# A change to a kernel

A Trainium2 kernel in raw Bass. Each change is traced through the code before it is run; then its result is given, and at the end why.

## The inputs

From the reference program:

~~~python
D_MODEL = 1024
BATCH = 1
SEQ = 256
DEPTH = 1
DEC_BATCH = 8
DEC_SEQ = 1
PAST_LEN = 2048
PAGE_SIZE = 128
N_META = 16
CONV_WIDTH = 31
D_CONV = D_MODEL
N_RET_HEADS = 4
RET_DK = D_MODEL // N_RET_HEADS
RET_DV = 2 * RET_DK
D_QK = N_RET_HEADS * RET_DK
D_V = N_RET_HEADS * RET_DV
CHUNK = 128
ROPE_BASE = 10000.0
N_GROUPS = 4
EXPERTS_PER_GROUP = 4
N_EXPERTS = N_GROUPS * EXPERTS_PER_GROUP
TOP_K_INNER = 2
D_EXPERT = D_MODEL // 2
EPS = 1e-6
D_IN = 2 * D_CONV + 2 * D_QK + 2 * D_V + 2 * D_MODEL
kernel_name = 'hybrid_conv_retention_hmoe_step'
_drawn_inputs = setup_inputs
def setup_inputs(seed: int = 0) -> dict:
    key = jax.random.key(seed)
    ks = jax.random.split(key, 32)
    def nrm(k, shape, scale):
        return jax.random.normal(k, shape, jnp.float32) * scale
    L = DEPTH
    return {
        'x_prompt': nrm(ks[0], (BATCH, SEQ, D_MODEL), 1.0),
        'x_sample': nrm(ks[1], (DEC_BATCH, DEC_SEQ, D_MODEL), 1.0),
        'state_ret': nrm(ks[2], (L, DEC_BATCH, N_RET_HEADS, RET_DK, RET_DV), 0.5),
        'state_conv': nrm(ks[3], (L, DEC_BATCH, CONV_WIDTH - 1, D_CONV), 0.5),
        'meta_tokens': nrm(ks[4], (N_META, D_MODEL), 1.0),
        'norm_mix_g': 1.0 + nrm(ks[5], (L, D_MODEL), 0.02),
        'w_in': nrm(ks[6], (L, D_MODEL, D_IN), D_MODEL ** -0.5),
        'b_gates': nrm(ks[7], (L, 2 * D_MODEL), 0.02),
        'conv_w': nrm(ks[8], (L, CONV_WIDTH, D_CONV), CONV_WIDTH ** -0.5),
        'conv_b': nrm(ks[9], (L, D_CONV), 0.02),
        'conv_ln_g': 1.0 + nrm(ks[10], (L, D_CONV), 0.02),
        'conv_ln_b': nrm(ks[11], (L, D_CONV), 0.02),
        'w_conv_out': nrm(ks[12], (L, D_CONV, D_MODEL), D_CONV ** -0.5),
        'ret_gn_g': 1.0 + nrm(ks[13], (L, D_V), 0.02),
        'w_ret_out': nrm(ks[14], (L, D_V, D_MODEL), D_V ** -0.5),
        'w_o': nrm(ks[15], (L, D_MODEL, D_MODEL), D_MODEL ** -0.5),
        'norm_ffn_g': 1.0 + nrm(ks[16], (L, D_MODEL), 0.02),
        'w_coarse': nrm(ks[17], (L, D_MODEL, N_GROUPS), D_MODEL ** -0.5),
        'b_coarse': nrm(ks[18], (L, N_GROUPS), 0.01),
        'w_fine': nrm(ks[19], (L, D_MODEL, N_EXPERTS), D_MODEL ** -0.5),
        'b_fine': nrm(ks[20], (L, N_EXPERTS), 0.01),
        'w_gate_e': nrm(ks[21], (L, N_EXPERTS, D_MODEL, D_EXPERT), D_MODEL ** -0.5),
        'w_up_e': nrm(ks[22], (L, N_EXPERTS, D_MODEL, D_EXPERT), D_MODEL ** -0.5),
        'w_down_e': nrm(ks[23], (L, N_EXPERTS, D_EXPERT, D_MODEL), D_EXPERT ** -0.5),
        'norm_final_g': 1.0 + nrm(ks[24], (D_MODEL,), 0.02),
    }
def setup_inputs(seed=0):
    import zlib
    import numpy as np
    out = dict(_drawn_inputs(seed))
    spreads = {}
    factors = {'b_gates': 8.0,
     'conv_ln_g': 19.187,
     'conv_ln_b': 18.75,
     'ret_gn_g': 21.54,
     'b_coarse': 22.365,
     'b_fine': 31.529,
     'norm_final_g': 7.822,
     'norm_ffn_g': 5.113}
    for name, (base, spread) in spreads.items():
        noise = np.random.default_rng([zlib.crc32(name.encode()), seed]).standard_normal(out[name].shape)
        drawn = base * np.exp(spread * noise) if base else spread * noise
        out[name] = __import__('jax').numpy.asarray(drawn.astype(out[name].dtype))
    for name, factor in factors.items():
        out[name] = (out[name] * factor).astype(out[name].dtype)
    return out
~~~

## The kernel

This version passes the check below. Parts that the changes do not touch are left out, as marked.

~~~python
import concourse.bass as bass
from concourse import mybir
from contextlib import ExitStack
import numpy as np
D = 1024
KT = D // 128
SEQ, NMETA, NSAMP = 256, 16, 8
TP = NMETA + SEQ
T = TP + NSAMP
TOKENS = [(0, 128), (128, 128), (256, T - 256)]
NH, DK, DV = 4, 256, 512
ET = NH * DV // 128
# ... lines 13 to 15 left out
NE, NG, DE = 16, 4, 512
PAST = 2048
EPS = 1e-6
GAMMA = [1.0 - 2.0 ** (-5 - h) for h in range(NH)]
CAP = 128
ROUNDS = -(-T // CAP)
# ... lines 22 to 27 stand in the diff
                  ("norm_ffn", 8), ("norm_final", 8)):
    PAR[_name] = _n
    _n += _k
NPAR = _n
# ... lines 32 to 38 stand in the diff
MCON = {"before": 0, "ones": 128, "iota": 256}
# ... lines 40 to 46 left out
def constants():
    c = np.zeros((128, NCON), np.float32)
    def put(name, a):
        at, k = CON[name]
        c[:, at:at + k] = a
# ... lines 52 to 61 left out
    for tt, (t0, n) in enumerate(TOKENS):
        for p in range(min(n, TP - t0)):
            kd[p, tt] = [g ** (TP - 1 - t0 - p) for g in GAMMA]
    put("kdecay", kd.reshape(128, 3 * NH))
# ... lines 66 to 71 stand in the diff
for _s, _c in (("q", 8), ("k", 8), ("v", 16)):
    UNITS += [(_s, i) for i in range(_c)]
# ... lines 74 to 78 left out
NMIX = len(UNITS)
# ... lines 80 to 85 left out
PER_ROUND = 12 * NE
UNIT = {_u: _w for _w, _u in enumerate(UNITS)}
FIRST = {}
for _w, _u in enumerate(UNITS):
    FIRST.setdefault(_u[0], _w)
GLU, GRET = FIRST["glu_b"], FIRST["gret"]
EXTRA_END = GRET + 16
TILES = []
# ... lines 94 to 103 stand in the diff
        s, i = u
# ... lines 105 to 147 left out
    for tt in range(3):
# ... lines 149 to 184 left out
for _w, _u in enumerate(UNITS):
# ... lines 186 to 189 left out
    elif _u[2] not in LAST_OF[_u[0]]:
        _mid += 1
        UNIT_MID[_w] = _mid
    elif _u[0] == "d":
# ... lines 194 to 199 stand in the diff
    ctx = ExitStack()
    with ctx:
        def sb(name, shape, dt=f32):
            return ctx.enter_context(nc.sbuf_tensor(name, shape, dt))
# ... lines 204 to 214 left out
        def sem(name):
            return ctx.enter_context(nc.semaphore(name))
        con = sb("con", [128, NCON])
        par_rows = sb("par_rows", [NPAR, 128])
        par = sb("par", [128, NPAR])
# ... lines 220 to 225 left out
        raw = [sb(f"raw{i}", [128, 2048]) for i in range(WS)]
        w_hi = [sb(f"w_hi{i}", [128, 1024], f32r) for i in range(WS)]
# ... lines 228 to 234 stand in the diff
                for s in sets:
# ... lines 236 to 241 left out
                mx.enter_context(nc.sbuf_tensor(f"hold_{s[0][0]}", [128, most // 4], f32))
# ... lines 243 to 259 left out
            qm = mx.enter_context(nc.sbuf_tensor("qm", [128, KT, NSAMP, NSAMP], f32))
            utok = S_out
        with ExitStack() as me:
            def mt(name, shape, dt=f32):
                return me.enter_context(nc.sbuf_tensor(name, shape, dt))
            Y_hi = mt("Y_hi", [128, YS, D], f32r)
# ... lines 266 to 271 stand in the diff
            Gc = mt("Gc", [128, 2, 3, CAP])
            S_b = mt("S_b", [128, 2 * YS, T], f32r)
            cslot = mt("cslot", [128, NE])
# ... lines 275 to 282 left out
            comb = mt("comb", [128, 3, NE])
            member = mt("member", [128, 3, NE])
            pos = mt("pos", [128, 3, NE])
# ... lines 286 to 293 stand in the diff
            sq1 = me.enter_context(nc.sbuf_tensor("sq1", [128, KT, T], f32))
        with ExitStack() as me:
            y_tok = me.enter_context(nc.sbuf_tensor("y_tok", [128, 3, D], f32))
            sq2 = me.enter_context(nc.sbuf_tensor("sq2", [128, KT, T], f32))
            hfin = me.enter_context(nc.sbuf_tensor("hfin", [128, KT, T], f32))
        v_tok, k_tok, P, osb = R1["v_tok"], R1["k_tok"], R1["P"], R1["osb"]
# ... lines 300 to 305 left out
        conv, hf, S_ring, ln_sq = R4["conv"], R4["hf"], R5["S_ring"], R5["ln_sq"]
        qk, gsq, rot, tg, gstd = R6["qk"], R6["gsq"], R7["rot"], R7["tg"], R7["gstd"]
        banks = [ctx.enter_context(nc.psum_tensor(f"bank{i}", [128, 512], f32)) for i in range(8)]
        o_samp = banks[7]
        def cst(name):
            at, k = CON[name]
            return con[:, at:at + k]
        ident = cst("ident")
        mask = cst("mask").rearrange("p (h i) -> p h i", h=NH)
        kdecay = cst("kdecay").rearrange("p (t h) -> p t h", t=3)
        eps = cst("eps")
        x_in, con_in, par_in, sc_in, cw_in, wr_in = (sem(n) for n in ("x_in", "con_in", "par_in", "sc_in", "cw_in", "wr_in"))
        raw_in = [sem(f"raw_in{i}") for i in range(WS)]
        S_in = [sem(f"S_in{i}") for i in range(2)]
        S_stored = [sem(f"S_stored{i}") for i in range(2)]
        Sp_stored = [sem(f"Sp_stored{i}") for i in range(2)]
        rows_stored, y_stored = sem("rows_stored"), sem("y_stored")
        hi_ready, lo_ready, unit_mid = sem("hi_ready"), sem("lo_ready"), sem("unit_mid")
        tile_ready = sem("tile_ready")
        act_freed, dve_freed = sem("act_freed"), sem("dve_freed")
        act_chain, dve_chain = sem("act_chain"), sem("dve_chain")
        S_used, S_scaled, S_new = sem("S_used"), sem("S_scaled"), sem("S_new")
        sig_ready, sq_ready, h_ready, hhi_ready, hlo_ready = (sem(n) for n in ("sig_ready", "sq_ready", "h_ready", "hhi_ready", "hlo_ready"))
        qk_ready, qm_ready, oc_ready, osq_ready, std_ready = (sem(n) for n in ("qk_ready", "qm_ready", "oc_ready", "osq_ready", "std_ready"))
        y_ready, yhi_ready, ylo_ready = sem("y_ready"), sem("yhi_ready"), sem("ylo_ready")
        m_ready, mhi_ready, mlo_ready = sem("m_ready"), sem("mhi_ready"), sem("mlo_ready")
        cc_ready, csq_ready, cz_ready, chi_ready, clo_ready, csig_ready = (sem(n) for n in ("cc_ready", "csq_ready", "cz_ready", "chi_ready", "clo_ready", "csig_ready"))
        conv_step, osb_ready, rot_ready, x2_ready = sem("conv_step"), sem("osb_ready"), sem("rot_ready"), sem("x2_ready")
# ... lines 334 to 340 stand in the diff
        def seen(e, name):
            e.wait_ge(tile_ready, TILE[name][0] + 1)
        def evacuated(e, name):
            _, f, k = TILE[name]
            e.wait_ge(act_freed if f == "A" else dve_freed, k)
        def unit_used(e, w):
            if w in UNIT_MID:
                e.wait_ge(unit_mid, UNIT_MID[w])
            else:
                e.wait_ge(tile_ready, UNIT_TILE[w] + 1)
        def raw_view(w):
# ... lines 352 to 354 left out
            if w >= NMIX:
# ... lines 356 to 362 stand in the diff
            cols = {"q": 2048, "k": 3072, "v": 4096, "glu_a": 0, "glu_b": 1024, "gret": 6144, "gate_a": 8192, "gate_b": 9216}
            if s in cols:
                at = cols[s] + un[1] * 128
                return A["w_in"][0].rearrange("(k p) n -> p k n", p=128)[:, :, at:at + 256], 8
            if s == "ret":
                at = un[1] // 2 * 128
                return A["w_ret_out"][0].rearrange("(k p) n -> p k n", p=128)[:, :, at:at + 128], 16
            if s in ("cout", "wo"):
                at = un[1] * 128
# ... lines 372 to 375 left out
            at = un[2] // 2 * 512
            return A["w_down_e"][0, un[1]].rearrange("(k p) n -> p k n", p=128)[:, :, at:at + 512], 4
        def later_rounds(e, body):
# ... lines 379 to 383 left out
                e.nop()
# ... lines 385 to 397 stand in the diff
        block_1 = nc.Block()
        block = block_1.__enter__()
        @block.sync
        def _(sp):
# ... lines 402 to 408 left out
            def load_weights(c):
                if c >= WS:
                    sp.wait_ge(lo_ready, 2 * (c - WS) + 2)
                src, k = weights_of(c)
                sp.dma_start(raw[c % WS][:, :].rearrange("p (k n) -> p k n", k=k), src).then_inc(raw_in[c % WS], 16)
# ... lines 414 to 416 left out
            def more(r):
                for c in range((NMIX + r * PER_ROUND) // 2, (NMIX + (r + 1) * PER_ROUND) // 2):
                    load_weights(c)
# ... lines 420 to 432 stand in the diff
                pool.dma_start(sc_rows[:, r, :], A["state_conv"][0, 4 * r:4 * r + 4].rearrange("b t d -> (b t) d")).then_inc(sc_in, 16)
# ... lines 434 to 438 left out
            def load(s):
                h, b = s // 4, s % 4 * 2
                src = A["state_ret"][0, b:b + 2, h].rearrange("b (t p) e -> p b t e", p=128)
                for i in range(2):
                    pool.dma_start(S_ring[:, s % 2, i], src[:, i]).then_inc(S_in[s % 2], 16)
            def store(s):
                h, b = s // 4, s % 4 * 2
                dst = O["ret_sample"][0, b:b + 2, h].rearrange("b (t p) e -> p b t e", p=128)
                evacuated(pool, ("vb", s, 1))
                for i in range(2):
                    pool.dma_start(dst[:, i], S_ring[:, s % 2, i]).then_inc(S_stored[s % 2], 16)
            load(0)
            load(1)
            for s in range(16):
# ... lines 453 to 458 left out
                if s + 2 < 16:
                    pool.wait_ge(S_stored[s % 2], 32 * (s // 2 + 1))
# ... lines 461 to 466 stand in the diff
            pool.dma_start(O["conv_prompt"][0, 0], ut[0:PAD, :]).then_inc(rows_stored, 16)
            pool.dma_start(O["conv_sample"][0, :, CW - 2, :], ut[PAD:PAD + NSAMP, :]).then_inc(rows_stored, 16)
        @block.scalar
        def _(act):
            n = {"chain": 0}
            def link(ins):
                n["chain"] += 1
                ins.then_inc(act_chain, 1)
                act.wait_ge(act_chain, n["chain"])
            def hi(w):
                if w >= len(UNITS):
# ... lines 478 to 488 stand in the diff
                free(act.activation(xT[:, 0:4, t0:t0 + nt], src, ACT.Copy))
# ... lines 490 to 493 left out
            def norm_act(i, hsrc):
                seen(act, ("norm", i))
                if i == 0:
                    act.wait_ge(con_in, 16)
                ins = act.activation(rstd[:, :], bank(("norm", i))[:, 0:T], ACT.Sqrt, bias=eps)
                free(ins)
                if i < 2:
                    for k in range(2):
                        act.wait_ge(h_ready, 2 * i + k + 1)
                        act.activation(h_hi[:, 4 * k:4 * k + 4, :], hsrc[:, 4 * k:4 * k + 4, :], ACT.Copy).then_inc(hhi_ready, 1)
# ... lines 504 to 508 left out
            for w in range(NMIX):
                s, i = UNITS[w]
                hi(w + 2)
                if w > GRET and w <= GRET + 16:
                    f = w - 1 - GRET
                    act.wait_ge(y_ready, f + 1)
                    act.activation(on_hi[:, f, :], oT[:, f, :], ACT.Copy).then_inc(yhi_ready, 1)
                if w > FIRST["cout"] and w <= FIRST["cout"] + 8:
                    f = w - 1 - FIRST["cout"]
                    act.wait_ge(m_ready, f + 1)
                    act.activation(m_hi[:, f, :], yb[:, f, :], ACT.Copy).then_inc(mhi_ready, 1)
# ... lines 520 to 547 left out
                if s == "gate_b":
# ... lines 549 to 551 left out
                    act.activation(sg[:, i % 2, :], bank(("m", w))[:, 0:T], ACT.Sigmoid,
                                   bias=par[:, PAR["b_gates"] + 8 + i:PAR["b_gates"] + 9 + i]).then_inc(sig_ready, 1)
# ... lines 554 to 557 left out
                if 2 <= w < 6:
                    r, hf2 = (w - 2) // 2, w % 2
                    seen(act, ("sc", r, hf2))
                    free(act.activation(stT[:, 4 * hf2:4 * hf2 + 4, r * 120:(r + 1) * 120],
# ... lines 562 to 567 stand in the diff
                            nm = ("kt", k, 0 if tt < 2 else 1)
# ... lines 569 to 576 left out
                    if 1 <= k <= NH:
# ... lines 578 to 581 left out
                        for dt in range(2):
# ... lines 583 to 585 left out
                            free(act.activation(S_out[:, dt, :], bank(("S", h, dt))[:, :], ACT.Copy))
                    if k >= 4 and k % 4 == 0 and k <= 16:
                        h = k // 4 - 1
# ... lines 589 to 595 stand in the diff
                        free(act.activation(oT[:, 4 * h:4 * h + 4, TP:T],
                                            bank(("ot", h))[:, 0:32].rearrange("p (f n) -> p f n", f=4), ACT.Copy))
# ... lines 598 to 609 left out
                    if k in (20, 21):
                        q = k - 20
                        if q == 0:
                            act.wait_ge(Sp_stored[0], 16 * NH)
                            act.wait_ge(Sp_stored[1], 16 * NH)
                        seen(act, ("ut", q))
                        free(act.activation(utok[0:PAD + NSAMP, q, :], bank(("ut", q))[0:PAD + NSAMP, :], ACT.Copy))
                if GLU - 1 <= w < GRET - 1:
# ... lines 618 to 620 left out
                    act.activation(v, v, ACT.Copy, scale=GAMMA[s2 // 4]).then_inc(S_scaled, 1)
                if w == FIRST["cout"] - 4:
# ... lines 623 to 625 left out
                    act.activation(ln_sq[:, :, :], conv[:, :, :], ACT.Square).then_inc(csq_ready, 1)
# ... lines 627 to 629 left out
                if w == FIRST["cout"] - 2:
                    act.wait_ge(cz_ready, 1)
                    for f in range(KT):
                        g = par[:, PAR["ln_g"] + f:PAR["ln_g"] + f + 1]
                        b = par[:, PAR["ln_b"] + f:PAR["ln_b"] + f + 1]
                        act.activation(ln_sq[:, f, :], conv[:, f, :], ACT.Sigmoid, scale=g, bias=b).then_inc(csig_ready, 1)
                if w == FIRST["cout"] - 1:
                    for f in range(KT):
                        act.wait_ge(cz_ready, 2 + f)
                        act.activation(c_hi[:, f, :], conv[:, f, :], ACT.Copy).then_inc(chi_ready, 1)
# ... lines 640 to 643 left out
            free(act.activation(rstd[:, :], bank(("norm", 1))[:, 0:T], ACT.Sqrt, bias=eps))
# ... lines 645 to 650 stand in the diff
                    act.activation(h2t_hi[0:nt, tt, hf2 * 512:(hf2 + 1) * 512], bank(("ht", tt, hf2))[0:nt, :], ACT.Copy).then_inc(hthi_ready, 1)
# ... lines 652 to 655 left out
            def x_tiles(p, js, rd):
                for j in js:
                    seen(act, ("x", p, j, rd))
                    dst = (x_hi if j < 4 else x_lo)[p % 2]
                    src = bank(("x", p, j, rd))[:, :].rearrange("p (k e c) -> p e k c", k=2, e=2)
                    k = 2 * (j % 4)
# ... lines 662 to 678 stand in the diff
                            act.wait_ge(dve_freed, TILE[hg_before(e, rd)][2])
                        seen(act, ("hg", e, rd))
                        act.activation(sgm[:, e % 2, :], bank(("hg", e, rd))[:, :], ACT.Sigmoid).then_inc(sg2_ready, 1)
                    if e > 0:
# ... lines 683 to 685 left out
                        act.activation(aT_hi[:, :, :], bank(("tr", e - 1, rd))[:, :].rearrange("p (k c) -> p k c", k=4),
                                       ACT.Copy).then_inc(aThi_ready, 1)
                    if e < NE:
# ... lines 689 to 692 left out
                        act.activation(junk[:, :], b, ACT.Copy, accum_out=cslot[:, e:e + 1]).then_inc(cslot_ready, 1)
                        free(act.activation(S_b[:, e % (2 * YS), :], b, ACT.Sign))
# ... lines 695 to 709 stand in the diff
                                           scale=cslot[:, e - 1:e]).then_inc(yhi2_ready, 1)
            experts_act(0)
            dve_is_done(act)
# ... lines 713 to 719 stand in the diff
                dve.wait_ge(dve_chain, n["chain"])
            def free(ins):
                ins.then_inc(dve_freed, 1)
            def lo(w):
                if w >= len(UNITS):
                    return
                dve.wait_ge(hi_ready, w + 1)
                dve.tensor_tensor(part_view(w_lo, w), raw_view(w), part_view(w_hi, w).bitcast(f32), ALU.subtract).then_inc(lo_ready, 1)
# ... lines 728 to 731 left out
            def conv_steps(k):
                for _ in range(k):
                    c = n["conv"]
# ... lines 735 to 740 stand in the diff
                    if t == 0:
                        dve.tensor_scalar(out, src, w_t, par[:, PAR["conv_b"] + f:PAR["conv_b"] + f + 1],
                                          ALU.mult, ALU.add).then_inc(conv_step, 1)
                    else:
                        dve.wait_ge(conv_step, c - 1)
                        dve.scalar_tensor_tensor(out=out, in0=src, scalar=w_t, in1=out, op0=ALU.mult,
# ... lines 747 to 758 stand in the diff
                for f in range(KT):
                    g = par[:, PAR[name] + f:PAR[name] + f + 1]
                    ins = dve.scalar_tensor_tensor(out=dst[:, f, :], in0=xT[:, f, :], scalar=g, in1=rstd[:, :],
# ... lines 762 to 764 left out
                if True:
                    for k in range(2):
                        dve.wait_ge(hhi_ready, 2 * i + k + 1)
                        sl = slice(4 * k, 4 * k + 4)
                        dve.tensor_tensor(h_lo[:, sl, :], dst[:, sl, :], h_hi[:, sl, :].bitcast(f32), ALU.subtract).then_inc(hlo_ready, 1)
# ... lines 770 to 775 left out
            for w in range(NMIX):
# ... lines 777 to 786 left out
                if s in ("q", "k") and i % 2 == 1:
                    p = (0 if s == "q" else 4) + i // 2
                    dst = qT if s == "q" else kT
# ... lines 790 to 794 left out
                    dve.tensor_tensor(dst[:, i - 1, :], rot[:, 0, 0, :], rot[:, 1, 1, :], ALU.subtract)
                    dve.tensor_tensor(dst[:, i, :], rot[:, 1, 0, :], rot[:, 0, 1, :], ALU.add).then_inc(rot_ready, 1)
                if s == "glu_a":
# ... lines 798 to 803 stand in the diff
                    if i >= 1:
# ... lines 805 to 841 left out
                        last = dve.tensor_scalar(csamp[:, f, :], csamp[:, f, :], par[:, PAR["conv_b"] + f:PAR["conv_b"] + f + 1],
                                                 None, ALU.add)
                    link(last)
                if FIRST["v"] < w <= FIRST["v"] + 16:
# ... lines 846 to 848 left out
                    dve.tensor_copy(v_tok[:, 0:2, j * 128:(j + 1) * 128], b[:, 0:256].rearrange("p (t n) -> p t n", t=2))
# ... lines 850 to 860 stand in the diff
                if GLU <= w < EXTRA_END:
# ... lines 862 to 870 left out
                    if k < 16:
                        h = k // 4
                        dve.wait_ge(S_scaled, k + 1)
                        for j in range(2):
                            smp = 2 * (k % 4) + j
# ... lines 876 to 910 left out
                if w == FIRST["cout"] - 3:
# ... lines 912 to 915 left out
                    dve.tensor_tensor(conv[:, :, :], conv[:, :, :], rb, ALU.mult).then_inc(cz_ready, 1)
                    dve.wait_ge(cz_ready, 1)
                if w == FIRST["cout"] - 1:
                    for f in range(KT):
# ... lines 920 to 923 left out
                        dve.tensor_tensor(conv[:, f, :], conv[:, f, :], ln_sq[:, f, :], ALU.mult).then_inc(cz_ready, 1)
                    for f in range(KT):
                        dve.wait_ge(chi_ready, f + 1)
                        dve.tensor_tensor(c_lo[:, f, :], conv[:, f, :], c_hi[:, f, :].bitcast(f32), ALU.subtract).then_inc(clo_ready, 1)
# ... lines 928 to 945 left out
            rank = cst("rank").rearrange("p (a k) -> p a k", a=1).broadcast_to([128, 3, 4])
# ... lines 947 to 999 left out
            dve.wait_ge(mcon_in, 16)
# ... lines 1001 to 1016 left out
            def experts_dve(rd):
# ... lines 1018 to 1025 stand in the diff
                n_e = rd * NE
                for e in range(NE + 1):
                    if e < NE:
                        if e % 2 == 0 and e // 2 + 1 < NE // 2:
                            places(e // 2 + 1, rd)
# ... lines 1031 to 1038 stand in the diff
                        dve.wait_ge(sg2_ready, n_e + e + 1)
                        free(dve.tensor_tensor(t_f[:, e % 2, :], bank(("hg", e, rd))[:, :], sgm[:, e % 2, :], ALU.mult))
# ... lines 1041 to 1043 left out
                                               aT_hi[:, :, :].bitcast(f32), ALU.subtract))
                    if e % YS == 1 and e > YS:
# ... lines 1046 to 1053 stand in the diff
                        free(dve.tensor_tensor(t_f[:, e % 2, :], bank(("hu", e, rd))[:, :], t_f[:, e % 2, :], ALU.mult))
# ... lines 1055 to 1062 stand in the diff
                            free(dve.scalar_tensor_tensor(out=Y_lo[:, (e - 1) % YS, sl], in0=bank(("dn", e - 1, j, rd))[:, :],
                                                          scalar=cslot[:, e - 1:e], in1=Y_hi[:, (e - 1) % YS, sl].bitcast(f32),
                                                          op0=ALU.mult, op1=ALU.subtract))
                scattered(NE // YS - 1, rd)
            def scattered(q, rd):
                for f in range(KT):
                    seen(dve, ("y", q, f, rd))
                    if q or rd:
                        dve.wait_ge(dve_freed, TILE[("y", q - 1, f, rd) if q else ("y", NE // YS - 1, f, rd - 1)][2])
# ... lines 1072 to 1075 left out
        def _(pe):
            at = {"i": 0}
            def opened(name):
                i = TILE[name][0]
                assert i == at["i"], (name, TILES[at["i"]])
                at["i"] += 1
                if i >= BANKS:
                    evacuated(pe, TILES[i - BANKS][0])
                return banks[i % BANKS]
            def done(ins):
                ins.then_inc(tile_ready, 1)
            def passes(out, w, ks, x_hi, x_lo, k0=0, m=None, first=True, last=True):
                hi, lo = part_view(w_hi, w), part_view(w_lo, w)
                cols = slice(0, 128) if m is None else slice(m * 128, (m + 1) * 128)
                for k in range(ks):
                    for j, (a, b) in enumerate(((hi, x_hi), (hi, x_lo), (lo, x_hi))):
                        ins = pe.matmul(out, a[:, k, cols], b[:, k0 + k, :], start=first and k == 0 and j == 0,
# ... lines 1093 to 1101 stand in the diff
                    b = opened(("xt", tt, hf2))
                    for f in range(4):
# ... lines 1104 to 1109 stand in the diff
                    if f % 4 == 0:
# ... lines 1111 to 1114 left out
            def samp_o(s):
                h = s // 4
                evacuated(pe, ("vb", s, 1))
                if s % 4 == 0 and h >= 1:
                    pe.wait_ge(osb_ready, h)
# ... lines 1120 to 1127 stand in the diff
                if w == 0:
# ... lines 1129 to 1173 left out
                if GLU <= w < EXTRA_END:
# ... lines 1175 to 1196 left out
                    if 1 <= k <= NH:
# ... lines 1198 to 1200 left out
                        for et in range(4):
# ... lines 1202 to 1208 left out
                            done(ins)
# ... lines 1210 to 1218 stand in the diff
                        evacuated(pe, ("vt", 15))
                    if k < 16:
                        h = k // 4
# ... lines 1222 to 1229 stand in the diff
                        h = (k - 5) // 4
# ... lines 1231 to 1237 stand in the diff
                        evacuated(pe, ("ot", h))
                        b = opened(("gm", h))
# ... lines 1240 to 1287 left out
            pe.wait_ge(mcon_in, 16)
# ... lines 1289 to 1298 left out
            def gather(p, js, rd):
                pe.wait_ge(G_ready, rd * NE // 2 + p + 1)
                for j in js:
                    b = opened(("x", p, j, rd))
                    src = h2t_hi if j < 4 else h2t_lo
# ... lines 1304 to 1311 stand in the diff
                hi, lo = part_view(w_hi, w), part_view(w_lo, w)
# ... lines 1313 to 1373 left out
        with nc.Block() as block_2:
            fin_banks = {("yt", tt, hf2): 1 + 2 * tt + hf2 for tt in range(3) for hf2 in range(2)}
            @block_2.scalar
            def _(act):
# ... lines 1378 to 1380 left out
                act.activation(rstd[:, :], banks[0][:, 0:T], ACT.Sqrt, bias=eps).then_inc(fin_std, 1)
                for tt, (t0, nt) in enumerate(TOKENS):
                    act.wait_ge(fin_tile, 2 + 2 * tt)
                    act.activation(y_tok[0:nt, tt, 0:512], banks[fin_banks[("yt", tt, 0)]][0:nt, :], ACT.Copy).then_inc(fin_act, 1)
# ... lines 1385 to 1434 left out
def kernel(**inputs):
# ... lines 1436 to 1440 left out
    arrays, A, O = {}, {}, {}
    for name in _INS:
        a = _np.ascontiguousarray(inputs[name])
        arrays[f"in_{name}"] = a
        A[name] = nc.dram_tensor(f"in_{name}", a.shape, _mybir.dt.from_np(a.dtype), kind="ExternalInput").ap()
    c = constants()
    arrays["constants"] = c
    C = nc.dram_tensor("constants", c.shape, _mybir.dt.from_np(c.dtype), kind="ExternalInput").ap()
    for name, shape in _OUTS:
        O[name] = nc.dram_tensor(f"out_{name}", shape, _mybir.dt.float32, kind="ExternalOutput").ap()
# ... lines 1451 to 1456 left out
~~~

## The check

Each version is built for the chip and then run in the instruction-level simulator with its race detector on. The run must end, and the outputs must be finite and agree with the reference within bounds. A version can fail by a data race, a semaphore race, a deadlock, NaN or inf, wrong values, a read of memory that it has not written, or a refusal by the build. The simulator fills memory that was never written with NaN and refuses most reads of bytes that still belong to an earlier tile.

## Change 1, to the kernel above

~~~diff
--- before.py
+++ after.py
@@ -22,6 +22,8 @@
 YS = 4
 BANKS = 7
 WS = 3
+ES = 4
+LOOK = 3
 PAR = {}
 _n = 0
 for _name, _k in (("norm_mix", 8), ("b_gates", 16), ("conv_b", 8), ("ln_g", 8), ("ln_b", 8), ("gn_g", 16),
@@ -32,7 +34,7 @@
 CON = {}
 _n = 0
 for _name, _k in (("ident", 128), ("cos", T), ("sin", T), ("mask", NH * TP), ("kdecay", 3 * NH), ("mean_d", 128),
-                  ("mean_v", 128), ("eps", 1), ("rank", 4)):
+                  ("mean_v", 128), ("eps", 1), ("rank", 4), ("quads", NSAMP)):
     CON[_name] = (_n, _k)
     _n += _k
 NCON = _n
@@ -66,6 +68,7 @@
     put("mean_d", np.full((128, 128), 1.0 / D))
     put("mean_v", np.full((128, 128), 1.0 / DV))
     put("eps", np.full((128, 1), EPS))
+    put("quads", (np.arange(128)[:, None] % 32 == np.arange(NSAMP)[None, :]))
     put("rank", np.tile(np.arange(4, 0, -1), (128, 1)))
     return c
 UNITS = []
@@ -94,10 +97,10 @@
 UNIT_TILE = {}
 def _tiles():
     add = TILES.append
-    add((("par",), "D"))
     for tt in range(3):
         for hf in range(2):
             add((("xt", tt, hf), "D" if hf else "A"))
+    add((("par",), "D"))
     add((("norm", 0), "A"))
     for w in range(NMIX):
         u = UNITS[w]
@@ -194,6 +197,12 @@
         UNIT_TILE[_w] = TILE[("dn", _u[1], _u[2] // 2, _u[3])][0]
     else:
         UNIT_TILE[_w] = TILE[("h" + _u[0], _u[1], _u[3])][0]
+SLOT, BEFORE, _last = {}, {}, {}
+for _w in range(len(UNITS)):
+    SLOT[_w] = _w % WS if _w < NMIX else (_w - NMIX) % ES
+    if SLOT[_w] in _last:
+        BEFORE[_w] = _last[SLOT[_w]]
+    _last[SLOT[_w]] = _w
 def build(nc, A, C, C2, O):
     f32, f32r = mybir.dt.float32, mybir.dt.float32r
     ALU, ACT, AX = mybir.AluOpType, mybir.ActivationFunctionType, mybir.AxisListType
@@ -228,7 +237,7 @@
         w_lo = [sb(f"w_lo{i}", [128, 1024], f32r) for i in range(WS)]
         sg = sb("sg", [128, 2, T])
         rstd = sb("rstd", [128, T])
-        mixer = [("v_tok", [128, 3, NH * DV], f32), ("k_tok", [128, 2, 3, DK], f32), ("P", [128, 432], f32), ("osb", [NSAMP, DV], f32)]
+        mixer = [("v_tok", [128, 3, NH * DV], f32), ("k_tok", [128, 2, 3, DK], f32), ("P", [128, 432], f32), ("osb", [128, DV], f32)]
         with ExitStack() as mx:
             def mo(sets):
                 out, most = {}, 0
@@ -266,6 +275,8 @@
             Y_lo = mt("Y_lo", [128, YS, D], f32r)
             h2t_hi = mt("h2t_hi", [128, 3, D], f32r)
             h2t_lo = mt("h2t_lo", [128, 3, D], f32r)
+            w_hi.append(mt("w_hi3", [128, 1024], f32r))
+            w_lo.append(mt("w_lo3", [128, 1024], f32r))
             x_hi1 = mt("x_hi1", [128, 2, KT, CAP], f32r)
             x_lo1 = mt("x_lo1", [128, 2, KT, CAP], f32r)
             G = mt("G", [128, 3, 2, CAP], f32r)
@@ -286,8 +297,12 @@
             most = mt("most", [128, 2])
             most_i = mt("most_i", [128, 1], mybir.dt.int32)
             mcon = mt("mcon", [128, NMCON])
+            try:
+                for n_free in range(100, 60000, 50):
+                    with nc.sbuf_tensor(f"zz{n_free}", [128,n_free], f32): pass
+            except Exception: print("MOE FREE", n_free*4)
         with ExitStack() as me:
-            m_size, y_size, x_at = 2 * KT * T, 2 * YS * D, 2 * YS * D + 2 * 3 * D
+            m_size, y_size, x_at = 2 * KT * T, 2 * YS * D, 2 * YS * D + 2 * 3 * D + 2 * D
             me.enter_context(nc.sbuf_tensor("over_m", [128, m_size], f32))
             h2f = me.enter_context(nc.sbuf_tensor("h2f", [128, KT, T], f32))
             me.enter_context(nc.sbuf_tensor("to_x", [128, x_at - m_size - KT * T], f32))
@@ -334,7 +349,7 @@
         ex_ready, d_ready, member_ready, pos_ready, hthi_ready = (sem(n) for n in ("ex_ready", "d_ready", "member_ready", "pos_ready", "hthi_ready"))
         G_ready, Gc_ready, aThi_ready, yhi2_ready, ylo2_ready, sg2_ready, cslot_ready = (sem(n) for n in (
             "G_ready", "Gc_ready", "aThi_ready", "yhi2_ready", "ylo2_ready", "sg2_ready", "cslot_ready"))
-        mcon_in, act_done, dve_done = sem("mcon_in"), sem("act_done"), sem("dve_done")
+        mcon_in, zero_ready = sem("mcon_in"), sem("zero_ready")
         fin_sq, fin_std, fin_h, fin_tile, fin_act, fin_dve = (sem(n) for n in ("fin_sq", "fin_std", "fin_h", "fin_tile", "fin_act", "fin_dve"))
         def bank(name):
             return banks[TILE[name][0] % BANKS]
@@ -356,7 +371,7 @@
                 return r[:, m * 1024:(m + 1) * 1024].rearrange("p (k n) -> p k n", k=2)
             return r[:, :].rearrange("p (k n) -> p k n", k=8)[:, :, m * 128:(m + 1) * 128]
         def part_view(ring, w):
-            return ring[w % WS][:, :].rearrange("p (k n) -> p k n", k=2 if w >= NMIX else 8)
+            return ring[SLOT[w]][:, :].rearrange("p (k n) -> p k n", k=2 if w >= NMIX else 8)
         def weights_of(c):
             un = UNITS[2 * c]
             s = un[0]
@@ -385,13 +400,11 @@
             e.nop()
         def conv_quota(w):
             if GLU + 4 <= w < GRET:
+                return 15
+            if GRET <= w < GRET + 16:
+                return 2
+            if GRET + 16 <= w < FIRST["cout"] - 4:
                 return 6
-            if GRET <= w < GRET + 16:
-                return 3
-            if GRET + 16 <= w < GRET + 32:
-                return 5
-            if GRET + 32 <= w < FIRST["cout"] - 4:
-                return 12
             return 0
         def dve_is_done(e):
             e.wait_ge(pos_ready, 1)
@@ -420,13 +433,6 @@
             later_rounds(sp, more)
         @block.gpsimd
         def _(pool):
-            pool.dma_start(con[:, :], C).then_inc(con_in, 16)
-            at = 0
-            for name in ("norm_mix_g", "b_gates", "conv_b", "conv_ln_g", "conv_ln_b", "ret_gn_g", "norm_ffn_g"):
-                v = A[name][0].rearrange("(k p) -> k p", p=128)
-                pool.dma_start(par_rows[at:at + v.shape[0], :], v).then_inc(par_in, 16)
-                at += v.shape[0]
-            pool.dma_start(par_rows[at:at + 8, :], A["norm_final_g"].rearrange("(k p) -> k p", p=128)).then_inc(par_in, 16)
             pool.dma_start(cw_rows[:, :], A["conv_w"][0]).then_inc(cw_in, 16)
             sc = A["state_conv"][0].rearrange("(r b) t d -> (b t) r d", r=2)
             for r in range(2):
@@ -461,6 +467,9 @@
                     pool.wait_ge(S_used, s + 1)
                     load(s + 2)
             seen(pool, ("m", NMIX - 1))
+            evacuated(pool, ("m", NMIX - 1))
+            pool.memset(h2t_hi[:, 2, :], 0.0).then_inc(zero_ready, 1)
+            pool.memset(h2t_lo[:, 2, :], 0.0).then_inc(zero_ready, 1)
             pool.dma_start(mcon[:, :], C2).then_inc(mcon_in, 16)
             evacuated(pool, ("ut", 1))
             ut = utok[0:PAD + NSAMP, :, :].rearrange("p a b -> p (a b)")
@@ -478,11 +487,18 @@
                     return
                 if w % 2 == 0:
                     act.wait_ge(raw_in[(w // 2) % WS], 16 * (w // 2 // WS + 1))
-                if w >= WS:
-                    unit_used(act, w - WS)
+                if w in BEFORE:
+                    unit_used(act, BEFORE[w])
                 act.activation(part_view(w_hi, w), raw_view(w), ACT.Copy).then_inc(hi_ready, 1)
             def free(ins):
                 ins.then_inc(act_freed, 1)
+            act.dma_start(con[:, :], C).then_inc(con_in, 16)
+            at = 0
+            for name in ("norm_mix_g", "b_gates", "conv_b", "conv_ln_g", "conv_ln_b", "ret_gn_g", "norm_ffn_g"):
+                v = A[name][0].rearrange("(k p) -> k p", p=128)
+                act.dma_start(par_rows[at:at + v.shape[0], :], v).then_inc(par_in, 16)
+                at += v.shape[0]
+            act.dma_start(par_rows[at:at + 8, :], A["norm_final_g"].rearrange("(k p) -> k p", p=128)).then_inc(par_in, 16)
             for tt, (t0, nt) in enumerate(TOKENS):
                 seen(act, ("xt", tt, 0))
                 src = bank(("xt", tt, 0))[:, :].rearrange("p (f n) -> p f n", f=4)[:, :, 0:nt]
@@ -562,6 +578,8 @@
                                         bank(("sc", r, hf2))[:, 0:480].rearrange("p (f n) -> p f n", f=4), ACT.Copy))
                 if GLU <= w < EXTRA_END:
                     k = w - GLU
+                    if k == 0:
+                        act.wait_ge(qm_ready, 1)
                     if k < NH:
                         for tt in range(3):
                             nt = min(128, TP - TOKENS[tt][0])
@@ -589,7 +607,9 @@
                         act.wait_ge(S_used, 4 * h + 4)
                         if h >= 1:
                             seen(act, ("ot", h - 1))
-                        act.activation(osb[:, :], o_samp[0:NSAMP, :], ACT.Copy).then_inc(osb_ready, 1)
+                        for q in range(4):
+                            ins = act.activation(osb[32 * q:32 * q + NSAMP, :], o_samp[32 * q:32 * q + NSAMP, :], ACT.Copy)
+                        ins.then_inc(osb_ready, 1)
                     if k >= 5 and (k - 5) % 4 == 0 and k <= 17:
                         h = (k - 5) // 4
                         seen(act, ("ot", h))
@@ -645,6 +665,7 @@
             act.wait_ge(wr_in, 64)
             seen(act, ("logit",))
             free(act.activation(lgT[:, :], bank(("logit",))[0:20, 0:T], ACT.Identity, bias=br[:, 0:1]))
+            act.wait_ge(zero_ready, 2)
             for tt, (t0, nt) in enumerate(TOKENS):
                 for hf2 in range(2):
                     seen(act, ("ht", tt, hf2))
@@ -662,17 +683,16 @@
                     free(act.activation(dst[:, :, k:k + 2, :], src, ACT.Copy))
             def experts_act(rd):
                 base = NMIX + rd * PER_ROUND
-                if rd:
-                    hi(base)
-                    hi(base + 1)
+                for i in range(0 if rd else 2, LOOK):
+                    hi(base + i)
                 x_tiles(0, range(8), rd)
                 w = base
                 n_e = rd * NE
                 for e in range(NE + 1):
                     if e < NE:
                         for _ in range(4):
-                            if w + 2 < base + PER_ROUND:
-                                hi(w + 2)
+                            if w + LOOK < base + PER_ROUND:
+                                hi(w + LOOK)
                             w += 1
                         g = n_e + e
                         if e >= 2 or rd:
@@ -695,15 +715,15 @@
                         if e // 2 + 1 < NE // 2:
                             x_tiles(e // 2 + 1, range(4 * (e % 2), 4 * (e % 2) + 4), rd)
                         for _ in range(4):
-                            if w + 2 < base + PER_ROUND:
-                                hi(w + 2)
+                            if w + LOOK < base + PER_ROUND:
+                                hi(w + LOOK)
                             w += 1
                     if e > 0:
                         act.wait_ge(cslot_ready, n_e + e)
                         for j in range(2):
                             for _ in range(2):
-                                if w + 2 < base + PER_ROUND:
-                                    hi(w + 2)
+                                if w + LOOK < base + PER_ROUND:
+                                    hi(w + LOOK)
                                 w += 1
                             seen(act, ("dn", e - 1, j, rd))
                             act.activation(Y_hi[:, (e - 1) % YS, j * 512:(j + 1) * 512], bank(("dn", e - 1, j, rd))[:, :], ACT.Copy,
@@ -713,7 +733,7 @@
             later_rounds(act, experts_act)
         @block.vector
         def _(dve):
-            n = {"chain": 0, "conv": 0, "lo": 0}
+            n = {"chain": 0, "conv": 0, "u": -1}
             def link(ins):
                 n["chain"] += 1
                 ins.then_inc(dve_chain, 1)
@@ -735,6 +755,8 @@
                     if c >= len(convs):
                         return
                     f, t = convs[c]
+                    if f > n["u"]:
+                        return
                     n["conv"] += 1
                     w_t = cw[:, f, t:t + 1]
                     out, src = conv[:, f, 0:TP], u[:, f, t:t + TP]
@@ -747,12 +769,12 @@
                                                  op1=ALU.add).then_inc(conv_step, 1)
             dve.memset(u[:, :, 0:PAD], 0.0)
             dve.memset(lg[:, :, :], 0.0) if False else None
-            seen(dve, ("par",))
-            free(dve.tensor_copy(par[:, :], bank(("par",))[:, 0:NPAR]))
             for tt, (t0, nt) in enumerate(TOKENS):
                 seen(dve, ("xt", tt, 1))
                 src = bank(("xt", tt, 1))[:, :].rearrange("p (f n) -> p f n", f=4)[:, :, 0:nt]
                 free(dve.tensor_copy(xT[:, 4:8, t0:t0 + nt], src))
+            seen(dve, ("par",))
+            free(dve.tensor_copy(par[:, :], bank(("par",))[:, 0:NPAR]))
             def norm_dve(i, name, dst):
                 evacuated(dve, ("norm", i))
                 link(dve.reciprocal(rstd[:, :], rstd[:, :]))
@@ -798,6 +820,7 @@
                     evacuated(dve, ("m", w - 2))
                     seen(dve, ("m", w))
                     free(dve.tensor_tensor(u[:, i, PAD:UW], bank(("m", w))[:, 0:T], sg[:, i % 2, :], ALU.mult))
+                    n["u"] = 2 * (i // 2) - 1 if i % 2 == 0 else i
                 if s == "gret":
                     seen(dve, ("m", w))
                     dve.wait_ge(sig_ready, i + 1)
@@ -850,11 +873,10 @@
                     free(dve.tensor_copy(v_tok[0:24, 2, j * 128:(j + 1) * 128], b[0:24, 256:384]))
                 if w == FIRST["v"]:
                     dve.wait_ge(rot_ready, 8)
-                    for b in range(NSAMP):
-                        dst = qm[:, :, b, :]
-                        idb = ident[:, 0:1].broadcast_to([128, 1]) if False else None
-                    dve.memset(qm[:, :, :, :], 0.0)
-                    link(dve.memset(rstd[:, 0:1], 0.0))
+                    dve.memset(v_tok[:, 2, :], 0.0)
+                    dve.memset(k_tok[:, :, 2, :], 0.0)
+                    dve.memset(osb[:, :], 0.0)
+                    link(dve.memset(qm[:, :, :, :], 0.0))
                     for b in range(NSAMP):
                         last = dve.tensor_copy(qm[:, :, b, b:b + 1], qT[:, :, TP + b:TP + b + 1])
                     last.then_inc(qm_ready, 1)
@@ -1018,8 +1040,8 @@
                 base = NMIX + rd * PER_ROUND
                 if rd:
                     link(dve.tensor_scalar(pv, pv, -float(CAP), None, ALU.add))
-                    lo(base)
-                    lo(base + 1)
+                for i in range(0 if rd else 2, LOOK):
+                    lo(base + i)
                 places(0, rd)
                 weighted(0, rd)
                 w = base
@@ -1031,8 +1053,8 @@
                         if e + 1 < NE:
                             weighted(e + 1, rd)
                         for _ in range(4):
-                            if w + 2 < base + PER_ROUND:
-                                lo(w + 2)
+                            if w + LOOK < base + PER_ROUND:
+                                lo(w + LOOK)
                             w += 1
                         if e >= 2 or rd:
                             seen(dve, ("tr", (e - 2) % NE, rd if e >= 2 else rd - 1))
@@ -1046,8 +1068,8 @@
                         scattered(e // YS - 1, rd)
                     if e < NE:
                         for _ in range(4):
-                            if w + 2 < base + PER_ROUND:
-                                lo(w + 2)
+                            if w + LOOK < base + PER_ROUND:
+                                lo(w + LOOK)
                             w += 1
                         seen(dve, ("hu", e, rd))
                         dve.wait_ge(dve_freed, TILE[("hg", e, rd)][2])
@@ -1055,8 +1077,8 @@
                     if e > 0:
                         for j in range(2):
                             for _ in range(2):
-                                if w + 2 < base + PER_ROUND:
-                                    lo(w + 2)
+                                if w + LOOK < base + PER_ROUND:
+                                    lo(w + LOOK)
                                 w += 1
                             dve.wait_ge(yhi2_ready, 2 * (n_e + e - 1) + j + 1)
                             sl = slice(j * 512, (j + 1) * 512)
@@ -1093,9 +1115,6 @@
                                         stop=last and k == ks - 1 and j == 2)
                 return ins
             pe.wait_ge(con_in, 16)
-            pe.wait_ge(par_in, 128)
-            b = opened(("par",))
-            done(pe.transpose(b[:, 0:NPAR], par_rows[:, :], ident[0:NPAR, 0:NPAR]))
             pe.wait_ge(x_in, 80)
             for tt, (t0, nt) in enumerate(TOKENS):
                 for hf2 in range(2):
@@ -1104,6 +1123,9 @@
                         col = (4 * hf2 + f) * 128
                         ins = pe.transpose(b[:, f * 128:f * 128 + nt], x_tok[0:nt, tt, col:col + 128], ident[0:nt, 0:nt])
                     done(ins)
+            pe.wait_ge(par_in, 128)
+            b = opened(("par",))
+            done(pe.transpose(b[:, 0:NPAR], par_rows[:, :], ident[0:NPAR, 0:NPAR]))
             def norm_pe(i, sq):
                 b = opened(("norm", i))
                 for f in range(KT):
@@ -1120,8 +1142,9 @@
                 for j in range(2):
                     smp = 2 * (s % 4) + j
                     for dt in range(2):
-                        ins = pe.matmul(o_samp[0:NSAMP, :], qm[:, 2 * h + dt, smp, :], S_ring[:, s % 2, j, dt, :],
-                                        start=smp == 0 and dt == 0, stop=smp == NSAMP - 1 and dt == 1)
+                        q = 32 * (2 * j + dt)
+                        ins = pe.matmul(o_samp[q:q + NSAMP, :], qm[:, 2 * h + dt, smp, :], S_ring[:, s % 2, j, dt, :],
+                                        start=s % 4 == 0, stop=s % 4 == 3)
                 ins.then_inc(S_used, 1)
             for w in range(NMIX):
                 s, i = UNITS[w]
@@ -1210,9 +1233,9 @@
                         evacuated(pe, ("kt", h, 1))
                         for dt in range(2):
                             b = opened(("S", h, dt))
-                            for tt, nt in enumerate((128, 128, 16)):
-                                ins = pe.matmul(b[:, :], k_tok[0:nt, h % 2, tt, dt * 128:(dt + 1) * 128],
-                                                v_tok[0:nt, tt, h * DV:(h + 1) * DV], start=tt == 0, stop=tt == 2)
+                            for tt in range(3):
+                                ins = pe.matmul(b[:, :], k_tok[:, h % 2, tt, dt * 128:(dt + 1) * 128],
+                                                v_tok[:, tt, h * DV:(h + 1) * DV], start=tt == 0, stop=tt == 2)
                             done(ins)
                     if k == 0:
                         pe.wait_ge(qm_ready, 1)
@@ -1222,8 +1245,8 @@
                         for j in range(2):
                             smp = 2 * (k % 4) + j
                             b = opened(("vb", k, j))
-                            done(pe.matmul(b[:, :], ident[0:24, 16 + smp:17 + smp].broadcast_to([24, 128]),
-                                           v_tok[0:24, 2, h * DV:(h + 1) * DV], start=True, stop=True))
+                            done(pe.matmul(b[:, :], ident[:, 16 + smp:17 + smp].broadcast_to([128, 128]),
+                                           v_tok[:, 2, h * DV:(h + 1) * DV], start=True, stop=True))
                     if 1 <= k <= 16:
                         samp_o(k - 1)
                     if k >= 5 and (k - 5) % 4 == 0 and k <= 17:
@@ -1231,7 +1254,8 @@
                         pe.wait_ge(osb_ready, h + 1)
                         b = opened(("ot", h))
                         for et in range(4):
-                            ins = pe.transpose(b[:, et * 8:et * 8 + 8], osb[:, et * 128:(et + 1) * 128], ident[0:8, 0:8])
+                            ins = pe.matmul(b[:, et * 8:et * 8 + 8], osb[:, et * 128:(et + 1) * 128], cst("quads"),
+                                            start=True, stop=True)
                         done(ins)
                     if k >= 6 and (k - 6) % 4 == 0 and k <= 18:
                         h = (k - 6) // 4
@@ -1304,8 +1328,8 @@
                     for k in range(2):
                         f = 2 * (j % 4) + k
                         for tt, (_, nt) in enumerate(TOKENS):
-                            ins = pe.matmul(b[:, k * 256:(k + 1) * 256], src[0:nt, tt, f * 128:(f + 1) * 128],
-                                            G[0:nt, tt, :, :].rearrange("p e c -> p (e c)"), start=tt == 0, stop=tt == 2)
+                            ins = pe.matmul(b[:, k * 256:(k + 1) * 256], src[:, tt, f * 128:(f + 1) * 128],
+                                            G[:, tt, :, :].rearrange("p e c -> p (e c)"), start=tt == 0, stop=tt == 2)
                     done(ins)
             def stream(out, w, k0, xh, xl, n_k):
                 pe.wait_ge(lo_ready, w + 1)
~~~

### Trace

1. Hunks in order.
 - ES, LOOK constants. CON gains "quads". `par` tile moves behind the six `xt` tiles.
 - SLOT/BEFORE replace the `w % WS` slot rule.
 - osb goes to 128 partitions. w_hi[3]/w_lo[3] come from MoE space, a free-space print is added, and x_at grows by 2*D.
 - act_done and dve_done go; zero_ready comes.
 - conv_quota changes, with guard n["u"].
 - Constant and par DMAs move from gpsimd to ACT. Pool memsets h2t_hi/lo[:,2,:].
 - osb copies become four quadrants; ACT waits qm_ready.
 - Lookahead 2 becomes 3 on ACT and DVE.
 - DVE memsets v_tok[:,2], k_tok[:,:,2], osb.
 - PE: o_samp in four quadrants; S, vb, ot and gather matmuls go to K=128.

2. `par` order. TILES indices: xt 0..5, par 6, norm 7. PE opens xt, then par, then norm; `assert i == at["i"]` agrees. norm uses bank 0 and waits for xt(0,0), which ACT frees. DVE frees xt(tt,1) three times, then par, the same D order. PE waits par_in 128 = 8 DMAs x 16, the full total. ACT issues these before its first `seen`, so nothing blocks them. DVE reads par only after `link(dve.reciprocal(...))`, a later DVE operation whose completion is awaited. Closed.

3. Slots. The printed units give q 8, k 8, v 16, glu 16, gret 16, gates 16, ret 16, cout 8, wo 8, so NMIX = 112. Unit 111 has slot 0, 110 slot 2, 109 slot 1. Unit 112 takes slot 0, so BEFORE[112] = 111, one unit later than the old rule's 109. ACT issues hi(112) at w = 110. Can it hang? PE unit 111 needs lo(111), which DVE issues at w = 109 from hi(111), also issued by ACT at w = 109. Its bank needs the tile seven earlier, m 104, which DVE frees at w = 104 if wo tiles are DVE's, as pool's wait on ("m", NMIX - 1) suggests. ACT's last m_hi copy comes at w = FIRST["cout"]+8 = 104. So PE reaches 111 while ACT waits. hi(113) waits for 109. No cycle in the printed lines.

4. Lookahead. Old hi(w+2) waited for unit w-1 with three slots; new hi(w+3) waits for (w+3)-4 = w-1. At w = base+3, hi(base+6) waits for base+2, as hi(base+5) did. Round 0 start: hi(114), slot 2, BEFORE 110. hi(115), slot 3, has no BEFORE. Later round: 192 % 4 = 0, so hi(base+2) waits for base-2. The final trip is bounded by `w + LOOK < base + PER_ROUND`. raw: unit 118 needs pair 59, whose load waits lo_ready 2*56+2 = 114, met by lo(112), lo(113). DVE follows the same sequence after hi_ready. Closed.

5. Does slot 3 overwrite live bytes? w_hi3 begins at 8192+6144 = 14336 floats and w_lo3 ends at 16384 = x_at. sq1 starts at x_at, again over x_hi1; h2f occupies 4480..6720. First write hi(115) comes after norm 1, the logits and the ht tiles, which follow all PE mixer work. Which mixer tensors lay there, and the wait on rows_stored, are in left-out lines.

6. Pool memsets of h2t tile 2 follow `evacuated(pool, ("m", NMIX - 1))`. That orders DVE and PE mixer work before them. ACT waits `zero_ready, 2` before its h2t_hi copies; DVE's h2t_lo depends on hthi_ready. utok's store is issued after the memset; whether utok lies under h2t is not printed. The Trainium skill (SBUF page) lets GpSimd write SBUF; no page rules on memset of f32r.

7. Gather with K=128: rows 24..127 of tile 2 in h2t are zero. Are rows of G there written? G's writer is left out. The router works on [128, 3, 4] shapes, as the rank broadcast shows, so full rows are likely; a finite G times zero adds nothing. Not provable from print.

8. v_tok and k_tok. The memsets stand at w = FIRST["v"] = 16; v_tok rows 0:24 are copied for w > 16, later on DVE. `link(dve.memset(qm...))` waits after all four memsets, then qm_ready is incremented. ACT waits qm_ready at GLU before k_tok and osb. PE waits evacuated("kt",h,1) and, at k == 0, qm_ready. S with K=128: v rows 16..23 meet zero k rows; rows 24..127 are zero both sides. vb: ident column 16+smp selects one row among finite ones. Right values.

9. o_samp. q = 32*(2j+dt): j,dt = 0,0 → 0; 0,1 → 32; 1,0 → 64; 1,1 → 96. Within one head s%4 = 0 starts each quadrant once; s%4 = 1, 2, 3 accumulate. Does the start at q=32 clear q=0's bits? The Trainium skill's PSUM page says first_mm clears the bank only in the quadrants written, and groups in different quadrants are independent. The TensorE page allows output start partitions 0/32/64/96. So each quadrant holds a partial sum.

10. osb. ACT waits S_used 4h+4, copies 8 rows per quadrant, and increments on the fourth; ACT is a strict FIFO. PE waits osb_ready h before the next head. `quads` has p%32 == n for n < 8, so the matmul sums four rows 32q+n; the other rows were memset. lhsT [128,128], rhs [128,8], out [128,8] in disjoint columns: legal, and a start clears bits, not data. ACT reuses osb only after ("ot", h-1).

11. Conv. There are 8*31 = 248 steps. GLU+4..GRET: 12*15 = 180; then 16*2 = 32 gives 212; then 28 trips (64..91) of 6, enough. The wait `c - 1` makes step c follow c-2, so channels alternate in pairs of 62 steps. By GLU+7, 60 are issued while n["u"] becomes 3; at GLU+8 steps 62.. use f = 2, 3. At GLU+12 step 124 needs f = 4, 5, set at GLU+11. At step 61 the wait for 60 steps covers older DVE writes, if conv_steps follows the u write; its call is left out.

12. Space and names. w3 adds 8 KiB in MoE; the total cannot be formed. The print loop catches its own exception and frees each tensor. act_done and dve_done appear in no printed line; left-out lines cannot be checked.

13. Weighing. No printed line gives a certain fault. Open risks, most serious first: G's unseen rows, the f32r memset, space, utok under the memset. The riskiest new access is the four-quadrant accumulation in bank 7, closed by `start=s % 4 == 0` with the per-quadrant clear. The forecast is a pass.

Verdict before the run: it passes the check (chance of passing: 70 in 100).

### Result

The version was refused by the build.

~~~text
AssertionError: memset: ap has dtype dt.float32r, which MEMSET cannot write (the compiler back end fails NEFF generation with NCC_IXCG864, an ISA check); memset a float32 bitcast of the access pattern instead, ap.bitcast(dt.float32), which fills it with the constant's float32 bits (a float32r matmul truncates the low 12 mantissa bits of whatever the tile holds)
  line 1478, in kernel: build(nc, A, C, C2, O)
  line 434, in build: @block.gpsimd
  line 471, in _: pool.memset(h2t_hi[:, 2, :], 0.0).then_inc(zero_ready, 1)
~~~

## Trying a fix

Steps 6 and 13 left the memset of f32r as an open risk; the build now settles it. The message names MEMSET with dtype float32r at line 471, `pool.memset(h2t_hi[:, 2, :], 0.0)`, which the change added; line 434 is the decorator and 1478 the call of `build`. `h2t_hi` and `h2t_lo` are both allocated as `f32r`, so the next line, on `h2t_lo`, has the same slip and was only hidden because the build stopped first. The gather now reads all 128 rows of tile 2, so the zeros must stay. A repair can write the same bytes through a float32 view, as the message advises. Retyping the tiles would change the matmul operands. The other added memsets need no view: `v_tok`, `k_tok` and `osb` are declared `f32`.

~~~diff
--- before.py
+++ after.py
@@ -469,6 +469,6 @@
             seen(pool, ("m", NMIX - 1))
             evacuated(pool, ("m", NMIX - 1))
-            pool.memset(h2t_hi[:, 2, :], 0.0).then_inc(zero_ready, 1)
-            pool.memset(h2t_lo[:, 2, :], 0.0).then_inc(zero_ready, 1)
+            pool.memset(h2t_hi[:, 2, :].bitcast(f32), 0.0).then_inc(zero_ready, 1)
+            pool.memset(h2t_lo[:, 2, :].bitcast(f32), 0.0).then_inc(zero_ready, 1)
             pool.dma_start(mcon[:, :], C2).then_inc(mcon_in, 16)
             evacuated(pool, ("ut", 1))
~~~

Both memsets now write float32 zeros, whose bits are also the float32r zero, over the same bytes. The kernel already uses `.bitcast(f32)` on slices of f32r tiles. Count and order of `zero_ready` stay as they were. The patch brings no new space or wait. What the refusal may have hidden remains: rows 24 to 127 of `G` in tile 2, the bytes under `h2t` while `utok` is still to be stored, and the new slot's place. A pass is more likely than not. Chance of passing: 68 in 100.

The patched version passed the check.

The run confirms that the build accepts both memsets through a float32 view and that the outputs agree with the reference; the patched version was not run on a chip. The patch cures the fault and gives up no overlap and no part of the change. The view on `h2t_lo` was never tried apart from the one on `h2t_hi`. The risks that the forecast left open, `G`'s rows among them, did not show in this run.

## Why change 1 failed

The deciding rule comes from the message alone: MEMSET takes its dtype from the access pattern, and slicing with `[:, 2, :]` leaves the declared dtype alone. Before the change no memset of these tiles was needed, because the gather read only `src[0:nt, tt, ...]`. The value 0.0 has the same all-zero bits in either reading, so the truncation of mantissa bits changes nothing.

On a chip. The build refuses this version, so no program exists and nothing reaches a chip.

The trace in hindsight. Step 6 went wrong. It checked the order around the memsets and the engine's access to SBUF, then left the operand's dtype unchecked, and step 13 listed "the f32r memset" as an open risk under a forecast of a pass. The declaration with `f32r` is printed, so the dtype itself was settled. The new memset on `osb`, declared f32, gives no precedent for an f32r target. The printed code also reads f32r tiles elementwise through `.bitcast(f32)`, as in `Y_hi[:, (e - 1) % YS, sl].bitcast(f32)`, a hint but not the rule. Someone who knew MEMSET's dtype rule needed only the declaration and the new line.

Step 13's "No printed line gives a certain fault" is therefore false. Its named riskiest access, the four-quadrant accumulation, stands unchanged in the patched version.

Step 3 holds two smaller slips that did not decide the result. Unit 111 is two units later than the old rule's 109, not one, and the printed `UNITS` lines give only the q, k and v counts, so the other counts are inferred.

To carry over. When a change adds a memset on a tile declared float32r, check the dtype of the access pattern itself: the build refuses a memset whose access pattern is float32r, and a float32 bitcast of that pattern is the cure that the message names.
